# A change to a kernel

A Trainium2 kernel in Tile. Each change is traced through the code before it is run; then its result is given, and at the end why.

## The inputs

From the reference program:

~~~python
D_MODEL = 1024
BATCH = 1
SEQ = 256
DEPTH = 2
GRID_W = 64
CTX_LEN = 256
HEAD_DIM = 128
FNET_GROUPS = 4
FNET_GROUP_DIM = 64
FNET_WIDTH = FNET_GROUPS * FNET_GROUP_DIM
GQA_Q_HEADS = 6
GQA_KV_HEADS = 2
GQA_GROUP = GQA_Q_HEADS // GQA_KV_HEADS
AB_IN_WIDTH = FNET_WIDTH + (GQA_Q_HEADS + 2 * GQA_KV_HEADS) * HEAD_DIM
AB_OUT_WIDTH = FNET_WIDTH + GQA_Q_HEADS * HEAD_DIM
ROPE_THETA = 10000.0
Q_BLOCK = 128
NA_HEADS = 8
NA_WIDTH = NA_HEADS * HEAD_DIM
NA_KH = 8
NA_KW = 16
NA_ROWS_PER_BLOCK = Q_BLOCK // GRID_W
NEG_INF = -1e30
N_EXPERTS = 64
TOP_K = 8
EXPERT_DIM = 256
SHARED_DIM = 256
ROUTE_SCALE = 2.5
MOE_BLOCK = 128
DN_ALPHA = (2 * DEPTH) ** 0.25
DN_BETA = (8 * DEPTH) ** -0.25
N_EVEN = (DEPTH + 1) // 2
N_ODD = DEPTH // 2
LN_EPS = 1e-6
RMS_EPS = 1e-6
kernel_name = "hybrid_fourier_gqa_natten_moe_deepnorm"
_drawn_inputs = setup_inputs
def setup_inputs(seed: int = 0) -> dict:
    key = jax.random.key(seed)
    ks = iter(jax.random.split(key, 32))
    D = D_MODEL
    def nrm(shape, scale):
        return jax.random.normal(next(ks), shape, jnp.float32) * scale
    return {
        "x": nrm((BATCH, SEQ, D), 1.0),
        "c": nrm((BATCH, D), 1.0),
        "ctx": nrm((BATCH, CTX_LEN, D), 1.0),
        "c_ctx": nrm((D,), 1.0),
        "w_mod": nrm((DEPTH, D, 6 * D), 0.5 * D ** -0.5),
        "b_mod": nrm((DEPTH, 6 * D), 0.02),
        "ln1_g": 1.0 + nrm((DEPTH, D), 0.05),
        "ln1_b": nrm((DEPTH, D), 0.02),
        "ln2_g": 1.0 + nrm((DEPTH, D), 0.05),
        "ln2_b": nrm((DEPTH, D), 0.02),
        "ab_w_in": nrm((N_EVEN, D, AB_IN_WIDTH), D ** -0.5),
        "ab_w_fnet": nrm((N_EVEN, FNET_GROUPS, FNET_GROUP_DIM, FNET_GROUP_DIM), FNET_GROUP_DIM ** -0.5),
        "ab_q_norm": 1.0 + nrm((N_EVEN, HEAD_DIM), 0.05),
        "ab_k_norm": 1.0 + nrm((N_EVEN, HEAD_DIM), 0.05),
        "ab_w_out": nrm((N_EVEN, AB_OUT_WIDTH, D), AB_OUT_WIDTH ** -0.5 * DN_BETA),
        "na_w_in": nrm((N_ODD, D, 3 * NA_WIDTH), D ** -0.5),
        "na_rpb": nrm((N_ODD, NA_HEADS, 2 * NA_KH - 1, 2 * NA_KW - 1), 0.5),
        "na_w_out": nrm((N_ODD, NA_WIDTH, D), NA_WIDTH ** -0.5 * DN_BETA),
        "moe_w_router": nrm((DEPTH, D, N_EXPERTS), D ** -0.5),
        "moe_bias": nrm((DEPTH, N_EXPERTS), 0.01),
        "moe_w_gate": nrm((DEPTH, N_EXPERTS, D, EXPERT_DIM), D ** -0.5),
        "moe_w_up": nrm((DEPTH, N_EXPERTS, D, EXPERT_DIM), D ** -0.5),
        "moe_w_down": nrm((DEPTH, N_EXPERTS, EXPERT_DIM, D), EXPERT_DIM ** -0.5 * DN_BETA),
        "sh_w_gate": nrm((DEPTH, D, SHARED_DIM), D ** -0.5),
        "sh_w_up": nrm((DEPTH, D, SHARED_DIM), D ** -0.5),
        "sh_w_down": nrm((DEPTH, SHARED_DIM, D), SHARED_DIM ** -0.5 * DN_BETA),
    }
def setup_inputs(seed=0):
    import zlib
    import numpy as np
    out = dict(_drawn_inputs(seed))
    spreads = {}
    factors = {'ctx': 3.64, 'ab_q_norm': 8.0, 'ab_k_norm': 8.0, 'na_rpb': 8.0}
    for name, (base, spread) in spreads.items():
        noise = np.random.default_rng([zlib.crc32(name.encode()), seed]).standard_normal(out[name].shape)
        drawn = base * np.exp(spread * noise) if base else spread * noise
        out[name] = __import__('jax').numpy.asarray(drawn.astype(out[name].dtype))
    for name, factor in factors.items():
        out[name] = (out[name] * factor).astype(out[name].dtype)
    return out
~~~

## The kernel

This version passes the check below. Parts that the changes do not touch are left out, as marked.

~~~python
import math
from contextlib import ExitStack, nullcontext
from itertools import chain
import numpy as np
import concourse.bass as bass
import concourse.tile as tile
from concourse import mybir
from concourse.bass import ds
from concourse._compat import with_exitstack
F32 = mybir.dt.float32
F32R = mybir.dt.float32r
BF = mybir.dt.bfloat16
I32 = mybir.dt.int32
AF = mybir.ActivationFunctionType
OP = mybir.AluOpType
# ... lines 16 to 18 left out
D = 1024
# ... lines 20 to 22 left out
NJ = 8
# ... lines 24 to 95 left out
def tile_block(ctx: ExitStack, tc: tile.TileContext, I, out):
    nc = tc.nc
    V, A, G, T, S = nc.vector, nc.scalar, nc.gpsimd, nc.tensor, nc.sync
    const = ctx.enter_context(tc.tile_pool(name="const", bufs=1))
    wp = ctx.enter_context(tc.tile_pool(name="wp", bufs=1))
    keep = ctx.enter_context(tc.tile_pool(name="keep", bufs=1))
    pp = ctx.enter_context(tc.tile_pool(name="pp", bufs=8, space=PSUM))
    dp = ctx.enter_context(tc.tile_pool(name="dp", bufs=1, space=DRAM))
    def bank(dt=F32):
        return pp.tile([128, 512], dt, name="bank", tag="bank")
# ... lines 106 to 113 left out
    def k4(shape, name="k4", dt=F32):
        return keep.tile(shape, dt, name=name, tag="k4", bufs=NK4)
    def k2(shape, name="k2", dt=F32):
        return keep.tile(shape, dt, name=name, tag="k2", bufs=5)
    def t8(shape, name="t8", dt=F32R):
        return keep.tile(shape, dt, name=name, tag="t8", bufs=4)
# ... lines 120 to 129 left out
    class Stream:
        def __init__(self, ahead):
            self.items, self.n_load, self.n_work, self.ahead = [], 0, 0, ahead
        def add(self, load, work):
# ... lines 134 to 160 left out
    acc = {}
# ... lines 162 to 168 left out
    G.iota(it, pattern=[[1, 512]], base=-int(FAR), channel_multiplier=0, allow_small_or_imprecise_dtypes=True)
    ib = const.tile([128, 160], BF, name="ib")
    G.iota(ib, pattern=[[1, 160]], base=1, channel_multiplier=0, allow_small_or_imprecise_dtypes=True)
    pid = const.tile([128, 1], F32, name="pid")
    G.iota(pid, pattern=[[1, 1]], base=0, channel_multiplier=1, allow_small_or_imprecise_dtypes=True)
    dif = k2([128, 128], "dif")
    G.iota(dif, pattern=[[1, 128]], base=0, channel_multiplier=-1, allow_small_or_imprecise_dtypes=True)
    ub = const.tile([128, 128], BF, name="ub")
    V.tensor_scalar(ub, dif, 0.0, None, op0=OP.is_gt)
# ... lines 178 to 205 left out
    for l in range(2):
        raw.append(const.tile([128, 7, 2, NJ], F32, name=f"raw{l}"))
        par.append(const.tile([128, 8 + 2 * l, NJ], F32, name=f"par{l}"))
# ... lines 209 to 212 left out
    def busy(n):
        p = bank()
        for _ in range(n):
            T.matmul(p[:, :128], onesf, onesf, start=True, stop=True)
# ... lines 217 to 232 left out
    def mod_columns(l, s, p, wait=False):
        def copy():
            m = k2([128, 512], "mods")
            A.copy(m, p)
            pend_mod.append(lambda: V.reduce_sum(raw[l][:, s // 2, :, (s % 2) * 4:(s % 2) * 4 + 4], group_rows(m), axis=AX.X))
# ... lines 238 to 279 left out
    def mod_stream(st, l, slices, done, alloc=w8, wait=False):
        stt = {}
        def item(s, h):
            def load():
                w = alloc([128, 4, 512])
                S.dma_start(w, mwt[l, :, 4 * h:4 * h + 4, s * 512:s * 512 + 512])
                return w
# ... lines 287 to 294 left out
        def last(w):
# ... lines 296 to 346 left out
    def rsqrt(y, v, t):
        V.tensor_scalar(t.bitcast(I32), v.bitcast(I32), 1, None, op0=OP.arith_shift_right)
        V.tensor_scalar(y.bitcast(I32), t.bitcast(I32), -1.0, float(0x5f3759df - 2 ** 31), op0=OP.mult, op1=OP.add)
        V.tensor_scalar(v, v, 0.5, None, op0=OP.mult)
        for _ in range(3):
            V.tensor_mul(t, y, y)
            V.tensor_mul(t, t, v)
            V.scalar_tensor_tensor(y, t, 1.5, y, op0=OP.subtract, op1=OP.mult)
    class Stats:
        def __init__(self, pool, n, bufs=1):
            self.mv = pool.tile([128, n, 2], F32, name="mv", tag=f"mv{n}", bufs=bufs)
            self.rs = pool.tile([128, 3, n], F32, name="rs", tag=f"rs{n}", bufs=bufs)
            self.pool, self.n = pool, n
        def of(self, xs, root=False):
            for t, x in enumerate(xs):
                st = self.pool.tile([128, 2, 6], F32, name="st", tag="st", bufs=2)
                for k in range(2):
                    V.bn_stats(st[:, k], x[:, k * 512:k * 512 + 512])
                V.bn_aggr(self.mv[:, t], st.rearrange("p a b -> p (a b)"))
            y, v, t = [self.rs[:, k] for k in range(3)]
            V.tensor_scalar(v, self.mv[:, :, 1], EPS, None, op0=OP.add)
            if root:
                A.activation(t, self.mv[:, :, 1], AF.Sqrt, bias=epst)
                V.reciprocal(y, t)
                V.tensor_mul(t, y, y)
                V.scalar_tensor_tensor(t, t, -0.5, v, op0=OP.mult, op1=OP.mult)
                self.last = V.scalar_tensor_tensor(y, t, 1.5, y, op0=OP.add, op1=OP.mult)
            else:
                rsqrt(y, v, t)
            return self
        def __getitem__(self, t):
            return self.mv[:, t, 0:1], self.rs[:, 0, t:t + 1]
    def softmax(p, nk, mixp, scale, bias=None):
# ... lines 380 to 384 left out
        V.tensor_scalar(mx[:, 1:2], mx[:, 0:1], -scale, None, op0=OP.mult)
        A.activation(ps[:, :nk], p[:, :nk], AF.Exp, bias=mx[:, 1:2], scale=scale, accum_out=mx[:, 2:3])
        V.reciprocal(mx[:, 3:4], mx[:, 2:3])
        V.tensor_scalar(ps[:, :nk], ps[:, :nk], mx[:, 3:4], None, op0=OP.mult)
        return ps
    def transpose_P(ps, nk, PT, q0):
# ... lines 391 to 394 left out
        order["PT"] = A.copy(PT[:, :n, q0:q0 + 128], p[:, :nk].rearrange("p (n q) -> p n q", q=128))
    order = {}
    def behind():
        return tc.issue_after(order["PT"].ins) if "PT" in order else nullcontext()
    def w_parts(shape, src, eng=V):
        wh, wl = k4(shape, "wh", F32R), k4(shape, "wl", F32R)
        order["parts"] = split(wh, wl, src, eng)
        return wh, wl
    ready_parts = {}
    def prefetch(w, jj, eng=V):
        if (id(w), jj) not in ready_parts:
            ready_parts[id(w), jj] = w_parts([128, 2, 512], two(w, jj), eng)
    def project(w, out_mm, tick, n=4, eng=V, nxt=None, within=None):
        ps = [bank() for _ in range(n)]
        for jj in range(0, NJ, 2):
            prefetch(w, jj, eng)
            wh, wl = ready_parts.pop((id(w), jj))
            if nxt:
                if jj + 2 < NJ:
                    prefetch(w, jj + 2, eng)
                elif nxt() is not None:
                    prefetch(nxt(), 0, eng)
# ... lines 417 to 424 left out
        def f(p, i, j, wh, wl):
            sl = slice(i * 128, i * 128 + 128)
            mm3(p, h(0, j, sl), h(1, j, sl), wh, wl, j == 0, j == NJ - 1)
        return f
    def channel_major(h, n):
        def f(p, i, j, wh, wl):
            c = slice(i * 128, i * 128 + 128)
            xh, xl = h(0, j, slice(0, n)), h(1, j, slice(0, n))
            mm3(p[:, :n], wh[:, c], wl[:, c], xh, xl, j == 0, j == NJ - 1)
# ... lines 434 to 438 left out
    def w_out_split(store, n, q, w):
        if q == 0:
            store[n] = [halves("wo", F32R) for _ in range(2)]
        hi, lo = [two(o, 2 * q) for o in store[n]]
        split(hi, lo, w, G)
    def mixer_ab(mp, st):
# ... lines 445 to 450 left out
        xt.extend(load_x(t) for t in range(4))
# ... lines 452 to 456 left out
        def mod_quarter(k):
            p = bank()
            for h_, w in enumerate(wm.pop(k)):
                if k == 0:
                    busy((10, 5)[h_])
                mod_mm(p, w.rearrange("p j s n -> p j (s n)"), range(4 * h_, 4 * h_ + 4))
            m = k2([128, 512], "mods")
            with tc.issue_after(order["parts"][0].ins) if k else nullcontext():
                A.copy(m, p)
            def later():
                q = group_rows(m)
                for a in range(2):
                    order["quarter"] = V.reduce_sum(raw[0][:, a, :, 2 * k:2 * k + 2], q[:, :, 2 * a:2 * a + 2], axis=AX.X)
                mod_affine(0, slice(2 * k, 2 * k + 2))
            pend_mod.append(later)
        mod_quarter(0)
        prefetch(ws[2], 0)
        busy(3)
# ... lines 475 to 479 left out
        busy(6)
        gn = mp.tile([128, 2, 128], F32, name="gn")
        for q, nm in enumerate(("ab_q_norm", "ab_k_norm")):
            ap = I[nm][0]
            G.dma_start(gn[:, q], bass.AP(tensor=ap.tensor, offset=ap.offset, ap=[[0, 128], [1, 128]]))
        cs = k2([128, 2, 2, 128], "cs")
        with tc.issue_after(order["quarter"].ins):
            V.memset(cs[:, 0, 0, 0:1], 0.0)
        G.dma_start(cs, I["rope"].rearrange("(t p) k d -> p t k d", p=128))
        cg = k4([128, 2, 2, 2, 128], "cg")
        gsw = gn.rearrange("p q (h a i) -> p q h a i", h=2, a=2)
        for t in range(2):
            G.tensor_mul(cg[:, t, 0], gn, cs[:, t, 0:1].to_broadcast([128, 2, 128]))
            for q in range(2):
                d = cg[:, t, 1, q].rearrange("p (h a i) -> p h a i", h=2, a=2)
                c_ = cs[:, t, 1].rearrange("p (h a i) -> p h a i", h=2, a=2)
                for a in range(2):
                    G.tensor_mul(d[:, :, a], gsw[:, q, :, 1 - a], c_[:, :, a])
# ... lines 498 to 500 left out
        qkT = [k4([128, 2, 512], "qkT") for _ in range(4)]
        vf = [k4([128, 4, 256], "vf") for _ in range(2)]
        def heads(x, s, q, h0):
            n = 2
            x = x.rearrange("p t (h d) -> p t h d", d=128)
            t1, t2 = [k2([128, 2, n, 128], "tt") for _ in range(2)]
            rr = mp.tile([128, 3, 4], F32, name="rr", tag="rr", bufs=6)
            r0, r1, r2 = [rr[:, k, :2 * n] for k in range(3)]
            for t in range(2):
                for k in range(n):
                    A.activation(t1[:, t, k], x[:, t, k], AF.Square, accum_out=rr[:, 1, t * n + k:t * n + k + 1])
            V.tensor_scalar(r1, r1, 1.0 / HD, EPS, op0=OP.mult, op1=OP.add)
# ... lines 513 to 526 left out
            def later():
# ... lines 528 to 531 left out
                A.copy(qkT[h0 // 2][:, :, s * 256:s * 256 + 256], p.rearrange("p (h q) -> p h q", h=2))
            return later
        def part(n, steps, within=None):
# ... lines 535 to 537 left out
            pj = [k4([128, 2, 512], "pj") for _ in range(2)] if nh == 4 else k4([128, 4, 256], "pj")
            xs = pj if nh == 4 else [pj[:, 0:2], pj[:, 2:4]]
            for t in range(4):
                A.copy(xs[t // 2][:, t % 2], ps[t][:, c0:c0 + nh * 128])
                if n == 0:
                    A.copy(vf[0][:, t], ps[t][:, :256])
                elif n == 2:
                    A.copy(vf[1][:, t], ps[t][:, 256:])
            return [lambda k=k, o=o: heads(xs[k][:, :, o * 128:o * 128 + 256], k, int(n == 2), (0, 2, 6)[n] + o)
                    for k in range(2) for o in range(0, nh, 2)]
        def fourier_0():
# ... lines 549 to 554 left out
            for hf in range(2):
                A.activation(bd[64 * hf:64 * hf + 64, :, :, 64 * hf:64 * hf + 64],
# ... lines 557 to 559 left out
        def fourier_a(gp):
            ab[gp] = k4([128, 2, 2, 256], "ab")
            for s in range(2):
# ... lines 563 to 565 left out
                A.copy(ab[gp][:, :, s, :], p.rearrange("p (k n) -> p k n", k=2))
# ... lines 567 to 578 left out
        def attend(h, s, t, ps):
            n = 4 if s == 0 else 2
            if t == 0:
                PTs[0] = k4([128, 4, 256], "PT")
# ... lines 583 to 595 left out
        def attention(extra):
            sms, late = {}, None
            for i in range(len(units) + 3):
# ... lines 599 to 603 left out
                if late:
                    late()
                late = None
                if 2 <= i < len(units) + 2:
                    late = attend(*units[i - 2], sms.pop(i - 2))
# ... lines 609 to 639 left out
        def pre(fs, k, out):
            return lambda: out.append(fs[k]())
# ... lines 642 to 646 left out
        xt.clear()
        l0 = loads(0)
        lq = part(1, steps(l0[0] + [pre(lk, 0, o1)], [pre(lk, 1, o1)] + l0[1], [run(o1, 0)] + l0[2], [run(o1, 1)] + l0[3]))
        yh, yl = [[t8([128, 4, 512], "yT") for _ in range(2)] for _ in range(2)]
        lq[0], lq[1] = (lambda f: lambda: o2.append(f()))(lq[0]), lq[1]
# ... lines 652 to 654 left out
        lq0 = part(0, steps([pre(lq, 1, o2)], [run(o2, 0), pre(lq, 2, o2)], [lambda: next(att), run(o2, 1), pre(lq, 3, o2)],
                            [lambda: next(att), run(o2, 2)]))
        o3.append(lq0[0]())
        o3.append(lq0[1]())
        fc = k4([128, 1024], "fc")
        dft = fc[:, 0:1024].rearrange("p (t n) -> p t n", t=2)
        cw = k4([128, 1024], "cw")
# ... lines 662 to 665 left out
        zero = k4([128, D], "zero")
        G.memset(zero, 0.0)
# ... lines 668 to 670 left out
        G.dma_start(cd, I["dftc"].rearrange("k a b -> a k b"))
        G.dma_start(wf, I["ab_w_fnet"][0].rearrange("g a b -> a g b"))
        G.memset(bd, 0.0)
        ex.update({2: [run(o2, 3)], 5: [fourier_0], 7: [o3[0], o3[1]], 8: [lambda: fourier_a(0)], 10: [lambda: fourier_b(0)],
                   12: [lambda: fourier_a(1)], 14: [lambda: fourier_b(1)]})
        at = [9 + 6 * n + 2 * q - (q > 1) for n in range(2) for q in range(4)]
# ... lines 677 to 679 left out
        def out_split(k):
            w_out_split(wo, k // 4, k % 4, wl_.pop(k))
            if k + 3 < 8:
                out_load(k + 3)
        for k in range(8):
            if k < 3:
                ex.setdefault(5 + k, []).append(lambda k=k: out_load(k))
            ex.setdefault(at[k], []).append(lambda k=k: out_split(k))
        for _ in att:
            pass
        return (lambda q, j, sl: (yh, yl)[q][j // 4][:, j % 4, sl]), wo
    na = {}
    def preload_na():
        W = I["na_w_in"][0].rearrange("(j p) n -> p j n", p=128)
        def load(c):
            w = halves()
            for h in range(2):
# ... lines 697 to 713 stand in the diff
        st = Stream(2)
        mod_stream(st, 1, range(6, 12), mod_rows,
                   lambda shape: mp.tile(shape, F32, name="mh", tag="mh", bufs=2))
        bt = []
        for t in range(2):
            b = w8([128, 8, 256], name="bias")
            S.dma_start(b, I["na_bias"][t])
            bt.append(b)
# ... lines 722 to 727 left out
        def fill(n, steps):
            steps = iter(steps)
            tick = lambda: next(steps)()
            qT[n] = k4([128, 4, 256], "qT")
            ps = project(na[n], channel_major(h, 256), tick, nxt=lambda: na[2 + n])
            del na[n]
            for i in range(4):
                A.activation(qT[n][:, i], ps[i][:, :256], AF.Copy, scale=SCALE)
            kv[n] = [w8([128, 4, 512], "kv") for _ in range(2)]
            ps = project(na[2 + n], channel_major(h, 512), tick, nxt=lambda: na[4 + n])
            del na[2 + n]
            for i in range(4):
                A.copy(kv[n][0][:, i], ps[i])
            if n == 0:
                na[3] = load(3)
            ps = project(na[4 + n], token_major(h), tick, nxt=lambda: na.get(1))
            del na[4 + n]
            for i in range(4):
                A.copy(kv[n][1][:, i], ps[i])
            if n == 0:
                na[5] = load(5)
# ... lines 749 to 753 left out
        def attend(n, hh, t, ps):
            PT = k4([128, 4, 128], "PT")
            transpose_P(ps, 512, PT, 0)
            def later():
# ... lines 758 to 761 left out
                A.copy(yT[n][:, hh, t * 128:t * 128 + 128], p[:, :128])
            return later
        def attention(units):
            sms, late = {}, None
            for i in range(len(units) + 3):
                if i < len(units):
                    with behind():
                        sms[i] = score(*units[i])
                if late:
                    late()
                late = None
# ... lines 773 to 789 stand in the diff
            for s, jj in a:
                turn(s, jj)
        tail = lambda: next(g, None)
        with tc.issue_after(last[0].ins), tc.issue_after(last[1].ins):
            fill(0, [lambda: turns((0, 2), (0, 3)), lambda: None, lambda: turns((1, 0), (1, 1)),
                     lambda: turns((1, 2), (1, 3))] + [st.tick] * 8)
        del xt[2:]
        yT.extend(k4([128, 4, 256], "yT") for _ in range(2))
# ... lines 798 to 801 left out
        for _ in g:
            pass
# ... lines 804 to 810 left out
        for n in range(2):
            wo.append(halves())
# ... lines 813 to 820 left out
        order.clear()
# ... lines 822 to 826 left out
        def out_of(t, mp, mid):
            pools.append(mp)
# ... lines 829 to 834 left out
            for i, a_ in enumerate(todo):
                if i == 4:
                    mid()
# ... lines 838 to 840 left out
                if 1 < i < 6:
                    with tc.issue_after(order_rows[1].ins):
                        next(aff, None)
            if t:
                for c_ in (kv, qT, bt, yT, wo):
                    c_.clear()
            return pos_.pop(t)
        return out_of
    def norm_h2(l, t, ps, rw_, mp):
        g1, A2, B2, lg, lb = rw_
        if l == 0 and t < 3:
            xt.append(load_x(t + 1))
        x = xt[t]
        for n in range(2):
# ... lines 855 to 857 left out
            V.scalar_tensor_tensor(x[:, sl], x[:, sl], ALPHA, tmp, op0=OP.mult, op1=OP.add)
        mu, rs = Stats(mp, 1, 2).of([x])[0]
        hp = t8([128, NJ, 128], "hp", F32) if l == 0 and t == 3 else k4([128, NJ, 128], "hp")
        hv, bv = hp.rearrange("t j p -> t p j"), B2.rearrange("t (p j) -> t p j", j=NJ)
        for n in range(2 if l == 0 else 1):
            sl, pl_ = (slice(n * 512, n * 512 + 512), slice(n * 64, n * 64 + 64)) if l == 0 else (slice(0, D), slice(0, 128))
            h2 = ps[n] if l == 0 else k4([128, D], "h2")
            V.scalar_tensor_tensor(h2, x[:, sl], mu, A2[:, sl], op0=OP.subtract, op1=OP.mult)
            last = V.scalar_tensor_tensor(hv[:, pl_], h2.rearrange("t (p j) -> t p j", j=NJ), rs, bv[:, pl_],
                                          op0=OP.mult, op1=OP.add)
        G.dma_start(h2d[t * 128:t * 128 + 128, :], hp.rearrange("t j p -> t (j p)"))
        def affine():
            with tc.issue_after(last.ins):
                V.scalar_tensor_tensor(x, x, mu, lg, op0=OP.subtract, op1=OP.mult)
                V.scalar_tensor_tensor(x, x, rs, lb, op0=OP.mult, op1=OP.add)
            if l == 0:
                G.dma_start(xd[t * 128:t * 128 + 128, :], x)
        return hp, affine
    def transpose_h2(hp):
        hT = k4([128, NJ, 128], "h2T")
        for q in range(2):
            p = bank()
            for j in range(4):
                T.transpose(p[:, j * 128:j * 128 + 128], hp[:, q * 4 + j], ident)
            A.copy(hT[:, q * 4:q * 4 + 4], p.rearrange("p (j q) -> p j q", j=4))
# ... lines 883 to 889 stand in the diff
        def load_gu(e, hs=(0, 1)):
            w = [w8([128, NJ, FF]) for _ in hs]
            for h, o in zip(hs, w):
                S.dma_start(o, I[("moe_w_gate", "moe_w_up")[h]][l, e].rearrange("o (p j) n -> p (o j) n", j=NJ))
            return w
        def load_dn(d_ap, tile=w8):
            w = tile([128, 2, D])
            S.dma_start(w, d_ap.rearrange("o (p j) n -> p (o j) n", j=2))
            return w
        def expert_dn(c, e):
# ... lines 900 to 902 left out
            wd = [k4([128, D], "dn"), mp.tile([128, D], F32, name="dnx")]
# ... lines 904 to 907 left out
        def experts(cs):
# ... lines 909 to 912 left out
            for h in range(2):
                for c, e in zip(new, es):
                    have[c][0].extend(load_gu(e, (h,)))
            for c, e in zip(new, es):
                have[c][1] = early.pop(c, None) or expert_dn(c, e)
# ... lines 918 to 926 left out
        for nm in ("sh_w_gate", "sh_w_up"):
            w = w8([128, NJ, FF])
            S.dma_start(w, I[nm][l].rearrange("(p j) n -> p j n", j=NJ))
            sh.append(w)
# ... lines 931 to 934 left out
        def route(t, hp):
            if l and t:
                busy(4)
            h2T.append(transpose_h2(hp))
            if l:
                h2p[t] = [k4([128, NJ, 128], "h2p", F32R) for _ in range(2)]
                A.copy(h2p[t][0], hp)
                G.tensor_sub(h2p[t][1], hp, h2p[t][0].bitcast(F32))
# ... lines 943 to 947 left out
            A.activation(sg, p[:, :NE], AF.Sigmoid)
# ... lines 949 to 956 left out
            V.scalar_tensor_tensor(sg, sg, 1.0, M[:, t], op0=OP.mult, op1=OP.mult, accum_out=ss[:, 0:1])
            V.reciprocal(ss[:, 1:2], ss[:, 0:1])
            V.tensor_scalar(sg, sg, ss[:, 1:2], RSCALE, op0=OP.mult, op1=OP.mult)
# ... lines 960 to 962 left out
        def route_T(t):
            p = bank()
            T.transpose(p[:NE, :128], sgs.pop(t), ident)
            A.copy(wT[:, t], p[:NE, :128])
# ... lines 967 to 972 left out
        G.memset(wt, 0.0)
        for t in range(nt):
            V.tensor_copy(wt[:, t, :NE, 3], pid.to_broadcast([128, NE]))
            G.memset(wt[:, t, :NE, 4], t * 128.0 - FAR)
        def running(dst, m, lo=0, hi=NE):
# ... lines 978 to 983 left out
            V.scalar_tensor_tensor(dst[:, :, lo:hi], p[:, :nt * NE].rearrange("p (t e) -> p t e", t=nt)[:, :, lo:hi],
                                   1.0, m[:, :, lo:hi], op0=OP.add, op1=OP.mult)
# ... lines 986 to 990 left out
        def ranks():
# ... lines 992 to 995 left out
            V.scalar_tensor_tensor(rk[:, 0:1], p[:NE, 0:1], rkc[l][:, 0:1], rkc[l][:, 1:2], op0=OP.mult, op1=OP.add)
# ... lines 997 to 1028 left out
        def token_index(i_, t_, e_):
            V.tensor_scalar(e_, t_, 0.0, pid[:t_.shape[0]], op0=OP.is_equal, op1=OP.mult)
            V.scalar_tensor_tensor(i_, t_, FAR, e_, op0=OP.add, op1=OP.add)
        def slot_info(sl, w_, t_, i_):
            V.reduce_sum(w_, sl[:, :, 0:3], axis=AX.X)
            V.tensor_add(t_, sl[:, :, 3], sl[:, :, 4])
            if l:
                V.tensor_scalar(i_, t_, FAR, None, op0=OP.add)
# ... lines 1037 to 1045 left out
        def slots(j0, j1):
# ... lines 1047 to 1049 left out
            def marks(j):
                ohs[j] = []
                for t in range(nt):
# ... lines 1053 to 1056 left out
                    ohs[j].append(oh)
# ... lines 1058 to 1069 left out
            for j in range(j0, j1):
# ... lines 1071 to 1076 left out
                for t, oh in enumerate(ohs.pop(j)):
# ... lines 1078 to 1088 left out
        def act(p, w):
            a = mp.tile([128, FF], F32, name="a", tag="k1", bufs=4)
            s = mp.tile([128, FF], F32, name="s", tag="k1", bufs=4)
            order["act"] = A.activation(s, p[:, :FF], AF.Silu)
            V.scalar_tensor_tensor(a, s, w, p[:, FF:], op0=OP.mult, op1=OP.mult)
            return a
        def act_sigmoid(p):
            a = mp.tile([128, FF], F32, name="a", tag="k1", bufs=4)
            s = mp.tile([128, FF], F32, name="s", tag="k1", bufs=4)
            A.activation(s, p[:, :FF], AF.Sigmoid)
# ... lines 1099 to 1101 left out
        def act_T(a, passes):
# ... lines 1103 to 1106 left out
            if passes == 4:
                aT = mp.tile([128, 2, 128], F32, name="aT", tag="k1", bufs=4)
                A.copy(aT, src)
# ... lines 1110 to 1115 left out
        def segments(segs):
# ... lines 1117 to 1119 left out
            for k, (c, lane, m, off) in enumerate(segs):
                w = 2 if all(sg_[1] % 2 == 0 and sg_[2] % 2 == 0 for sg_ in segs) else 1
                for i in range(lane, lane + m, w):
                    out.append((k, slice(32 * i, 32 * (i + w)), {"tile_position": (0, 32 * i)}))
            return out
        def gate_up(xT, ws, segs, mid=lambda: None):
            p = bank()
            for q in range(2):
# ... lines 1128 to 1131 left out
                if q == 0:
                    mid()
            return p
        def down(aT, ws, segs):
            ps = []
            for n in range(2):
# ... lines 1138 to 1143 left out
                ps.append(p)
            return ps
        def gu_parts(w, k):
            shape = [128, 4, FF]
            if k == 2:
                p = t8([128, 2] + shape[1:], "parts")
                wh, wl = p[:, 0], p[:, 1]
            else:
                wh, wl = k4(shape, "wh", F32R), k4(shape, "wl", F32R)
# ... lines 1153 to 1163 left out
        def down3(aT, w):
            ps = [bank(), bank()]
            for j in range(2):
                wh, wl = w_parts([128, D], w[1][:, j, :], V)
# ... lines 1168 to 1171 left out
        def shared_expert(t):
# ... lines 1173 to 1180 left out
            if l and t == 0:
                busy(6)
            aT = act_T(a, 4)
            yield
            acc[t] = k4([128, D], f"acc{t}")
            for n, p in enumerate(down(aT, [shared], [0])):
                V.tensor_copy(acc[t][:, n * 512:n * 512 + 512], p)
            yield
        if l == 0:
            xgs = [k4([128, D], f"xg{i}") for i in range(2)]
            for x in xgs:
                V.memset(x, 0.0)
        def both(xs, j0, xT):
            for k in range(2):
# ... lines 1195 to 1206 stand in the diff
                    return V.tensor_add(acc[t][:, r], acc[t][:, r], p)
                tmp = k2([128, 512], "tmp")
                V.tensor_mul(tmp, p, g2s[0][:, r])
                (G if l and r.start else V).tensor_add(xt[t][:, r], xt[t][:, r], tmp)
            return add_x
        def add_g2(t, r, p):
            V.tensor_add(xt[t][:, r], xt[t][:, r], p)
        def gather(x, idx_col):
            G.indirect_dma_start(out=x, out_offset=None, in_=h2d[:n2, :],
                                 in_offset=bass.IndirectOffsetOnAxis(ap=idx_col, axis=0),
                                 bounds_check=n2 - 1, oob_is_err=False)
        def slots_T(x, passes):
            if passes == 3:
                xT = [k4([128, NJ, 128], "xT", F32R) for _ in range(2)]
            else:
                xT = k4([128, NJ, 128], "xT")
            parts = [lambda j, sl, x=x: x[:, j, sl] for x in (xT if passes == 3 else [xT])]
            yield parts if passes == 3 else parts[0]
            for q in range(2):
# ... lines 1226 to 1231 left out
                else:
                    A.copy(xT[:, q * 4:q * 4 + 4], src)
                yield
        def gather_mm(j0):
# ... lines 1236 to 1242 left out
            xT = [k4([128, 4, 256], "xT") for _ in range(2)]
            n = len(two) * 128
            yield xT
            for q in range(4):
# ... lines 1247 to 1253 left out
                A.copy(xT[q // 2][:, q % 2 * 2:q % 2 * 2 + 2, :n],
# ... lines 1255 to 1261 left out
        def place(ps, t_col, times=None, ss=None):
            yy = t8([128, 2, D], "yy")
# ... lines 1264 to 1271 left out
        def send(j, ps):
            y = t8([128, D], "yd", F32)
            A.copy(y[:, :512], ps[0])
            V.tensor_copy(y[:, 512:], ps[1])
            for k, (c, lane, m, off) in enumerate(jobs[j]):
                i_ = (idx2 if k else idx)[:32 * m, j:j + 1]
                G.indirect_dma_start(out=accd[k][:, :], out_offset=bass.IndirectOffsetOnAxis(ap=i_, axis=0),
                                     in_=y[32 * lane:32 * (lane + m)], in_offset=None, compute_op=OP.add)
        def fetch(t):
            for a in accd:
                y = k4([128, D], "ad")
                G.dma_start(y, a[t * 128:t * 128 + 128, :])
                V.tensor_add(acc[t], acc[t], y)
        add = {0: lambda t, r, p: V.tensor_add(acc[t][:, r], acc[t][:, r], p)}
        def scatter(grp, order=[(t, n) for t in range(nt) for n in range(2)]):
            for t, n in order:
# ... lines 1288 to 1293 left out
                add[0](t, r, p)
# ... lines 1295 to 1299 left out
        def overflow():
# ... lines 1301 to 1315 left out
            V.tensor_scalar(rk[:, 4:5], p[:NE, 0:1], -FAR, None, op0=OP.add)
# ... lines 1317 to 1329 left out
            V.tensor_scalar(nbase, it[:, :MAXB], FAR, None, op0=OP.add)
            V.tensor_sub(nbase, nbase, p[:, 128:128 + MAXB])
            V.tensor_scalar(nbase, nbase, 128.0, None, op0=OP.mult)
            yield
        def root_table():
            with tc.issue_after(order["act"].ins):
                A.activation(warm, epst, AF.Sqrt)
        def last_job(j, sc, g2, add_x):
# ... lines 1338 to 1340 left out
            for h in range(2):
                for w, e in zip(wgu, es):
                    w.extend(load_gu(e, (h,)))
            wd = [w8([128, 2, D]) for _ in es]
# ... lines 1345 to 1348 left out
            xT = xs.pop(j)
            ss = tokens(tok[:, j:j + 1])
            def two_pieces():
                next(sc)
                next(sc)
            p = gate_up(xT, [[w] for w in wgu], segs, two_pieces)
            for _ in sc:
                pass
# ... lines 1357 to 1359 left out
            add[0] = add_g2
            for _ in scatter([place(ps, None, g2, ss)], [(t, n) for n in range(2) for t in range(nt)]):
                pass
            add[0] = add_x
        def overflow_blocks():
            n_blk = nc.values_load(nbk[0:1, 0:1], min_val=0, max_val=MAXB)
            with tc.For_i(0, n_blk) as i:
# ... lines 1367 to 1372 left out
                V.tensor_scalar(pc, opos[:, :, r].rearrange("p t o -> p (t o)"), nbase[:, ds(i, 1)], None,
                                op0=OP.subtract)
                wc = mp.tile([128, nt, 5], BF, name="wc", tag="wc")
                V.tensor_copy(wc, wt[:, :, r, :].rearrange("p t o k -> p t (o k)"))
                p = bank()
                for t in range(nt):
                    oh = mp.tile([128, 128], BF, name="oh", tag="oh", bufs=2 * nt)
                    V.tensor_scalar(oh, ib[:, :128], pc[:, t:t + 1], None, op0=OP.is_equal)
                    T.matmul(p[:, :5], oh, wc[:, t, :], start=t == 0, stop=t == nt - 1)
                w1 = mp.tile([128, 1], F32, name="w1", tag="w1")
                t1 = mp.tile([128, 1], F32, name="tk1", tag="tk1")
                i1 = mp.tile([128, 1], I32, name="i1", tag="i1")
# ... lines 1385 to 1391 stand in the diff
                xT = next(tr)
                for _ in tr:
                    pass
                p = gate_up(xT, [w], [0])
                for _ in scatter([place(down(act_mul(p, w1, 4), [w], [0]), t1)]):
                    pass
                stats()
        passes = []
        for sg_ in jobs:
            passes.append(3 if l == 0 and len(sg_) == 1 and len(passes) > 2 else 4)
        grp, sc = [], iter(())
        over = overflow()
        LA = 3 if l == 0 else 2
        with tc.manual_schedule(engines={mybir.EngineType.SP, mybir.EngineType.PE}):
            hps, h2p, have = {}, {}, {}
            def static(c):
                have[c] = [load_gu(slice(c, c + 1)), load_dn(I["moe_w_down"][l, c:c + 1], lambda shape: t8(shape, "dn", F32))]
# ... lines 1409 to 1413 left out
            def route_step(t):
                if t not in routes:
                    routes[t] = route(t, hps.pop(t))
                next(routes[t])
            lag = 2 if l == 0 else 1
            if l == 0:
                xt.append(load_x(0))
            for t in range(nt):
                if t % 2 == 0:
                    rw_ = [modrow(l, nm, t // 2) for nm in ("g1", "A2", "B2")] + lgb
                ps = out_of(t, mp, (lambda: route_step(t - lag)) if t >= lag else lambda: None)
# ... lines 1425 to 1446 left out
            if l == 0:
# ... lines 1448 to 1471 left out
                for _ in tr:
                    pass
                next(rank)
                sh_step(3)
            else:
# ... lines 1477 to 1490 left out
                for _ in gm:
                    pass
# ... lines 1493 to 1495 left out
            for j in range(njob - l):
# ... lines 1497 to 1500 left out
                if j == njob - 1:
                    g2s = [modrow(l, "g2", s) for s in range(nt // 2)]
                    for t in range(nt):
                        xt[t] = k4([128, D], f"xr{t}")
                        S.dma_start(xt[t], xd[t * 128:t * 128 + 128, :])
# ... lines 1506 to 1509 left out
                xT = xs.pop(j)
# ... lines 1511 to 1513 left out
                if j == njob - 1:
                    for _ in sc:
                        pass
                    pre()
                p = pre_p.pop(j, None) or (gate_up3(xT, ws[0]) if passes[j] == 3 else gate_up(xT, ws, segs))
                if l and j == 0:
                    pre_p[1] = gate_up(xs[1], [have[sg_[0]] for sg_ in jobs[1]], jobs[1])
                a = act(p, wsl[:, j:j + 1])
# ... lines 1522 to 1527 stand in the diff
                        sh_step(1)
                        slots_until(3)
                        gm = gather_mm(2)
                        both(xs, 2, next(gm))
                        for _ in gm:
                            pass
                        experts((NS, NS + 1))
                        pre_p[2] = gate_up(xs[2], [have[sg_[0]] for sg_ in jobs[2]], jobs[2])
# ... lines 1536 to 1544 left out
                for _ in range(n_piece // 2):
                    next(sc, None)
# ... lines 1547 to 1551 left out
                for _ in range(n_piece - n_piece // 2):
                    next(sc, None)
                ps = down3(aT, ws[0]) if passes[j] == 3 else down(aT, ws, segs)
                if j == 0:
                    for _ in rank:
                        pass
# ... lines 1558 to 1564 left out
                if l and j == njob - 2:
                    for _ in sc:
                        pass
                    add_x = add[0] = fold(g2s)
                if j in sent:
                    send(j, ps)
                else:
                    grp.append(place(ps, tok[:, j:j + 1]))
# ... lines 1573 to 1575 left out
                if len(grp) >= n_grp or j >= njob - 2:
                    for _ in sc:
                        pass
                    sc, grp = scatter(grp), []
            if l:
                last_job(njob - 1, sc, g2s[0], add_x)
                stats()
            else:
# ... lines 1584 to 1599 stand in the diff
        g2c.clear()
    def normalize(st, xs):
        for t, x in enumerate(xs):
            mu, rs = st[t]
            V.tensor_scalar(x, x, mu, rs, op0=OP.subtract, op1=OP.mult)
    def ln2_affine0():
        lg, lb = rows(I["ln2_g"][0], 128), rows(I["ln2_b"][0], 128)
        yield
        for t in range(2):
            V.tensor_mul(xt[t], xt[t], lg)
            yield
            V.tensor_add(xt[t], xt[t], lb)
            yield
    def finish1(st, lg, lb):
        def part(t, r):
            mu, rs = st[t]
            x = xt[t][:, r]
            V.scalar_tensor_tensor(x, x, mu, lg[:, r], op0=OP.subtract, op1=OP.mult)
            return V.scalar_tensor_tensor(x, x, rs, lb[:, r], op0=OP.mult, op1=OP.add)
        nm = const.tile([128, 1], F32, name="nm1")
        mu, rs = st[1]
        x = xt[1][:, 512:]
        V.tensor_scalar(nm, mu, rs, -1.0, op0=OP.mult, op1=OP.mult)
        A.activation(x, x, AF.Identity, bias=nm, scale=rs)
        G.tensor_mul(x, x, lg[:, 512:])
        G.tensor_add(x, x, lb[:, 512:])
        with tc.issue_after(part(0, slice(0, D)).ins):
            S.dma_start(out[0, 0:128, :], xt[0])
            part(1, slice(0, 512))
        S.dma_start(out[0, 128:256, :], xt[1])
    st = Stream(3)
    xt = []
    mix0 = ExitStack()
    mp = mix0.enter_context(tc.tile_pool(name="mix0", bufs=1))
# ... lines 1634 to 1637 left out
    def out0(t, mp, mid):
        ps = [bank(), bank()]
        sl = slice(t * 128, t * 128 + 128)
        for j in range(NJ):
            if j == 6:
                mid()
            for n in range(2):
                mm3(ps[n], yT(0, j, sl), yT(1, j, sl), row(wo[n][0], j), row(wo[n][1], j), j == 0, j == NJ - 1)
# ... lines 1646 to 1652 stand in the diff
    with tc.tile_pool(name="moe1", bufs=1) as mp:
        st, lgb = moe(1, out1, 2, mp)
        finish1(st, *lgb)
def _shape_constants():
    c = {}
    for l, pl in enumerate(PLANS):
        cols = np.zeros((128, 2, NE), np.float32)
        cols[:, 0] = pl.rank
# ... lines 1661 to 1663 left out
        for j, segs in enumerate(pl.jobs):
            c0 = min(s[0] for s in segs)
            for col, lane, n, _ in segs:
# ... lines 1667 to 1686 left out
def _head(a):
    h = np.zeros((128, 384), np.float32)
    h[:, 0:128] = np.eye(128)
    for l, parts in enumerate(([a["c"][0], a["c_ctx"], a["b_mod"][0], a["ln1_g"][0], a["ln1_b"][0]],
                               [a["b_mod"][1], a["ln1_g"][1], a["ln1_b"][1], a["ln2_g"][0], a["ln2_b"][0]])):
        h[:80, 128 + l * 128:256 + l * 128] = np.concatenate(parts).reshape(80, 128)
    return h
def _bias_layout(rpb):
# ... lines 1695 to 1699 left out
    rs = np.clip(qr - kh // 2, 0, rows - kh)
    cs = np.clip(qc - kw // 2, 0, cols - kw)
    ok = ((qr[None, :] >= rs[:, None]) & (qr[None, :] < rs[:, None] + kh)
# ... lines 1703 to 1709 left out
def kernel(**inputs):
# ... lines 1711 to 1717 left out
    arrays, I = {}, {}
    for n, a in host.items():
        arrays[f"in_{n}_dram"] = a
        I[n] = nc.dram_tensor(f"in_{n}_dram", a.shape, mybir.dt.from_np(a.dtype), kind="ExternalInput").ap()
    out = nc.dram_tensor("out_0_dram", (1, NTOK, D), F32, kind="ExternalOutput").ap()
# ... lines 1723 to 1726 left out
~~~

## The check

Each version is built for the chip and then run in the instruction-level simulator with its race detector on. The run must end, and the outputs must be finite and agree with the reference within bounds. A version can fail by a data race, a semaphore race, a deadlock, NaN or inf, wrong values, a read of memory that it has not written, or a refusal by the build. The simulator fills memory that was never written with NaN and refuses most reads of bytes that still belong to an earlier tile. Tile gives a tile its slot at its first write; tiles of one tag take their slots in the order in which the code first writes them, while other ready work may be reordered; a deadlock over slots is found when the kernel is built.

## Change 1, to the kernel above

~~~diff
--- before.py
+++ after.py
@@ -697,17 +697,18 @@
                 S.dma_start(w[h], W[:, 4 * h:4 * h + 4, c * 512:c * 512 + 512])
             return w
         na["load"] = load
+        na[0] = load(0)
         m = [halves() for _ in range(2)]
         for s in range(2):
             for h in range(2):
                 S.dma_start(m[s][h], mwt[1, :, 4 * h:4 * h + 4, 2048 + s * 512:2560 + s * 512])
-        na[0] = load(0)
         na["mod"] = m
     def mods_na():
         m = na.pop("mod")
         for s in range(2):
             mod_slice(1, 4 + s, m[s])
         mod_flush()
+        busy(14)
     def mixer_na(mp):
         load = na.pop("load")
         na[2], na[4], na[1] = load(2), load(4), load(1)
@@ -773,17 +774,16 @@
                 if 2 <= i < len(units) + 2:
                     late = attend(*units[i - 2], sms.pop(i - 2))
                 yield
-        busy(3)
         for jj in range(2):
             last = turn(0, jj)
-        busy(3)
-        prefetch(na[0], 0)
+        busy(10)
         with tc.issue_after(last[0].ins), tc.issue_after(last[1].ins):
+            prefetch(na[0], 2)
+            ahead = order["parts"][1]
+            prefetch(na[0], 4, G)
+        with tc.issue_after(ahead.ins):
             fold_ctx()
-            prefetch(na[0], 2)
-            prefetch(na[0], 4, G)
-        with tc.issue_after(last[1].ins):
-            normalize(Stats(mp, 2).of(xt[2:]), xt[2:])
+            normalize(Stats(mp, 2).of(xt[2:], True), xt[2:])
         order.clear()
         g = attention([(0, hh, t) for hh in range(4) for t in range(2)])
         def turns(*a):
@@ -883,7 +883,7 @@
         return hT
     h2d = dp.tile([512, D], F32, name="h2d")
     xd = dp.tile([512, D], F32, name="xd")
-    def moe(l, out_of, nt, mp, pre=lambda: None, post=lambda: None):
+    def moe(l, out_of, nt, mp, pre=lambda: None, mid=lambda: None, post=lambda: None):
         n2 = nt * 128
         pl = PLANS[l]
         NS = pl.ahead
@@ -1195,12 +1195,18 @@
                 xs[j0 + k] = lambda j, sl, k=k: xT[j // 4][:, j % 4, k * 128 + sl.start:k * 128 + sl.stop]
         after = []
         x_stats = Stats(mp, 2)
+        xn = []
         def stats():
             x_stats.of(xt[0:2], True)
+            if l == 0:
+                xn.extend(k4([128, D], "xn") for _ in range(2 - len(xn)))
+                for t in range(2):
+                    mu, rs = x_stats[t]
+                    order["xn"] = V.tensor_scalar(xn[t], xt[t], mu, rs, op0=OP.subtract, op1=OP.mult)
         def fold(g2s):
             for t in range(2):
                 V.tensor_mul(acc[t], acc[t], g2s[0])
-                V.tensor_add(xt[t], xt[t], acc[t])
+                order["fold"] = V.tensor_add(xt[t], xt[t], acc[t])
             g2c.extend(g2s[1:])
             def add_x(t, r, p):
                 if t > 1:
@@ -1385,7 +1391,7 @@
                 sl1 = mp.tile([128, 1, 5], F32, name="sl1", tag="sl1")
                 V.tensor_copy(sl1[:, 0], p[:, :5])
                 slot_info(sl1, w1, t1, i1)
-                x1 = k4([128, D], "x1")
+                x1 = t8([128, D], "x1", F32)
                 V.memset(x1, 0.0)
                 gather(x1, i1)
                 tr = slots_T(x1, 4)
@@ -1522,6 +1528,8 @@
                 if j == njob - 1:
                     root_table()
                     add[0] = fold(g2s)
+                    with tc.issue_after(order["fold"].ins):
+                        mid()
                 if l:
                     if j == 0:
                         next(rank)
@@ -1584,16 +1592,23 @@
                 for _ in range(4):
                     next(sc)
                 stats()
-                with tc.issue_after(x_stats.last.ins):
-                    for _ in sc:
-                        pass
+                add_x = add[0]
+                add[0] = lambda t, r, p: late.append(lambda: V.tensor_add(acc[t][:, r], acc[t][:, r], p))
+                for _ in sc:
+                    pass
+                add[0] = add_x
             if l:
                 after.extend(spread(lnc[:, k]) for k in range(2))
             post()
         overflow_blocks()
+        if l == 0:
+            xt[:2] = xn
         return x_stats, after
-    g2c = []
+    g2c, late = [], []
     def fold_ctx():
+        for f in late:
+            f()
+        late.clear()
         for t in (2, 3):
             V.tensor_mul(acc[t], acc[t], g2c[0])
             V.tensor_add(xt[t], xt[t], acc[t])
@@ -1646,7 +1661,7 @@
         return ps
     mix0.close()
     with tc.tile_pool(name="moe0", bufs=1) as mp:
-        normalize(moe(0, out0, 4, mp, preload_na, mods_na)[0], xt[:2])
+        moe(0, out0, 4, mp, preload_na, lambda: prefetch(na[0], 0), mods_na)
     with tc.tile_pool(name="mix1", bufs=1) as mp:
         with tc.manual_schedule(engines={mybir.EngineType.SP, mybir.EngineType.PE}):
             out1 = mixer_na(mp)
~~~

### Trace

1. The hunks, in order.
- `preload_na`: `na[0] = load(0)` moves ahead of the four `m` loads (big weight slots, SP queue).
- `mods_na`: adds `busy(14)`, one bank.
- `mixer_na`: `prefetch(na[0], 0)` leaves, and `busy(10)` replaces two `busy(3)`. Prefetches 2 and 4 come first, `fold_ctx` and the ctx normalize follow under `issue_after(ahead.ins)`, and `Stats.of` gets `True`.
- `moe` signature: new `mid`.
- `stats()`: for l == 0 two k4 tiles `xn` get the normalized `xt[0:2]`. `fold` records `order["fold"]`.
- Overflow body: `x1` moves from k4 to t8.
- Last job: `mid()` after fold.
- Layer 0 tail: remaining scatter adds are queued in `late`, and `add[0]` is restored.
- After `overflow_blocks()`, `xt[:2] = xn`. `fold_ctx` runs `late`. The call site drops `normalize`.

2. Names. The call `moe(0, out0, 4, mp, preload_na, lambda: prefetch(na[0], 0), mods_na)` binds pre, mid and post in signature order. The layer 1 call leaves the defaults. `gate_up` and `out_of` have their own `mid` parameters, which do not touch moe's. `late` is created by `g2c, late = [], []` in the block before either user runs. `add_x = add[0]` in the l == 0 branch reads what `add[0] = fold(g2s)` stored at j == njob - 1, so it is the function from fold.

3. Does `na[0]` exist at `mid()`? At j == njob - 1, `pre()` runs before gate-up, and `preload_na` sets `na[0]`. `mid()` comes after `act` and the fold. Its key `(id(na[0]), 0)` is later popped by `project` in `fill(0)` on the same list object, which `na` keeps alive until `del na[n]`. The data dependence from the DMA to the split is a tile dependence that Tile tracks.

4. Could the new V split wait for a slot that only later work frees? `load(0)` takes two tiles of [128, 4, 512]. It was fifth and sixth of six and is now first and second, so it needs fewer freed slots than before. If the last job uses three passes, `down3` writes k4 parts after those of `mid`, so a cycle would need `na[0]` to wait on the last job's own down weights. Being first of the six loads works against that. The number of big slots stands in left-out lines, so no exact count follows.

5. k4 pressure. At the layer 0 tail the printed holders are `xt` 4, acc[2:4] 2, g2 rows 2, parts 2 and xn 2, giving 12. The loop body adds `xT` 1, while `x1` moved out. Earlier in the last job the count is xr 4, acc 4, g2 2, `xT` up to 2, parts 2, and up to 2 for `down3` parts. acc[0] and acc[1] have their last read in fold. `NK4` is not printed. Mixer 0 alone takes qkT 4, vf 2, cg, fc, cw, zero, ab, PT and more, though not all live at once, so no lower bound on the pool follows. No overflow is shown, though this stays an uncounted risk.

6. t8 in the loop body. There are four slots. `x1` is [128, D] F32, 4 KiB, against [128, 2, D] yy at 8 KiB, so the slot size does not grow. `x1` is last read by the transposes, and then `place` takes one yy, so at most two are live. Every byte is written by `V.memset(x1, 0.0)` before the gather. Its dtype F32 suits the fp32 transpose with `ident`.

7. Late adds, run by hand. The default order is (0,0),(0,1),(1,0),(1,1),(2,0),(2,1),(3,0),(3,1). Four `next(sc)` reach `xt[0:2]` through `add_x`. Had one of those remained, the passing `stats()` would already have been early. The remaining four pieces call the queueing lambda. Its `t, r, p` are parameters of each call, so the inner closures keep distinct values. The targets are acc[2] and acc[3], as `if t > 1: return V.tensor_add(acc[t]...)` did.

8. Banks. Four stay held from the last scatter until `fold_ctx`, out of eight. `mods_na` needs about two plus one for `busy(14)`, so at most seven. The loop body's largest simultaneous need is two for `down`, plus one or two neighbours. Scatter pieces are consumed one by one by `add_x`. The first `turn`s and `busy(10)` share the other four, and each is evacuated without `fold_ctx`. Does any of those consumers sit behind the late adds? `fold_ctx` is ordered only after `ahead`, the V split of part 2, and that split depends on `na[0]` data and on `last`. The `last` splits come from turn(0, jj), which reads `xn`. No line makes a turn read xt[2:] before the fold. The chain runs one way.

9. Do the held banks keep their data across `For_i`? A tile live past the loop keeps its slot, because its release depends on all accessors, the late add included. Other matmuls with `start=True` clear written-bits only in their own bank, as the Trainium skill's PSUM page says of the zero region, and only bits, not data. A VectorE read ignores the bits. These groups are complete by then.

10. Arithmetic of the late adds with overflow. The loop body adds to acc[2:4] directly through the restored `add_x`, and the queued sums arrive after. Only summation order changes. `fold_ctx` empties `late` before multiplying by `g2c[0]`, so all terms get g2.

11. `xn` with overflow. `stats()` in the loop finds `len(xn)` equal to 2, allocates nothing, and rewrites both tiles from the raw `xt`, which the loop updates with `add_x`. With zero trips the first values stand. The old code normalized in place once after the loop, so the results agree. `xt[:2] = xn` follows the loop, and `ln2_affine0` reads `xt[t]` later. `xn` is in `keep`, so closing moe0 does not free it.

12. The `root=True` stats: Sqrt with bias `epst`, a reciprocal, then one Newton step, already used for x_stats. `self.mv` is written by `bn_aggr` first. `ahead = order["parts"][1]` is taken right after the V prefetch of part 2, before the G prefetch replaces the entry. `split` returns an indexable pair, as `order["parts"][0].ins` shows.

13. Removing `issue_after(x_stats.last.ins)` drops a scheduling edge, not a data wait. `busy(14)` writes a fresh bank from constants and nothing reads it.

14. Weighing. No certain fault appears. The riskiest access is the read of four PSUM banks after a dynamic loop, closed by the release rule and the four remaining banks. The residual risk is a slot deadlock in k4 or banks through counts in left-out lines. The version is expected to pass.

Verdict before the run: it passes the check (chance of passing: 77 in 100).

### Result

The version deadlocked.

~~~text
DeadlockException: Deadlock detected!
Tile bank_9471 (needed by I-9429, BassTileLoopBlock from kernel.py::1372) is waiting for a slot of tag 'bank' (without tag= or offset=, a tile's tag is its name) of pool 'pp' (bufs=8); only 4 of that tag's slots are held (by bank_9353, bank_9356, bank_9359, bank_9362), but this control-flow block can't start until as many are free as its body uses.
If the tiles on a line above must be live at the same time, raise bufs= for their tag or give some of them another tag.
  line 1738, in kernel: with tile.TileContext(nc) as tc:
~~~

## Trying a fix

The message says that the block of line 1372, the `For_i` of `overflow_blocks`, waits for `bank` slots: tag `bank` has bufs=8, four are held, and the body uses more than the other four. Where the body uses none of the held tiles, as with the four banks here, a block starts only when its whole need is free. The holders are most likely the scatter pieces (2,0), (2,1), (3,0), (3,1). `late.append(...)` only queues their `V.tensor_add`, and `fold_ctx`, traced after the loop, runs it. So the loop waits for releases that stand behind the loop. The queueing lambda, with its drain in `fold_ctx`, set this off. The four banks must have their last read before the block. Draining just before `overflow_blocks()` supplies that and leaves the adds written behind `stats()` and `mods_na`. More bufs cannot help, since PSUM has eight banks.

~~~diff
--- before.py
+++ after.py
@@ -1601,4 +1601,6 @@
                 after.extend(spread(lnc[:, k]) for k in range(2))
             post()
+        while late:
+            late.pop(0)()
         overflow_blocks()
         if l == 0:
@@ -1607,7 +1609,4 @@
     g2c, late = [], []
     def fold_ctx():
-        for f in late:
-            f()
-        late.clear()
         for t in (2, 3):
             V.tensor_mul(acc[t], acc[t], g2c[0])
~~~

The four adds now precede the loop and need only finished matmuls and `acc[2:4]`, so all eight banks can come free before the block starts. Their sums land before `fold_ctx` multiplies by `g2c[0]`, and layer 1 finds `late` empty. Four held banks during `mods_na` are unchanged from the version that was scheduled up to the loop. The remaining risk is a second shortage after the loop, in k4 with `xn` and the early parts, whose `NK4` is not printed. Chance of passing: 82 in 100.

The patched version passed the check.

The run confirms that the loop block can start once the queued adds are written before `overflow_blocks()`; the patched version was not run on a chip. That the queue holds exactly four adds fits the four banks in the message, but lines of `scatter` are left out, so the printed code alone does not show it. The patch cures the fault for the check. It gives up moving the layer 0 tail's adds to `acc[2:4]` past the loop into `fold_ctx`, but leaves them written after `stats()` and `post()`. The remaining hunks passed together, and no run tested one alone.

## Why change 1 failed

The rule that decides the case comes from the message: where its body uses none of the held tiles, a control-flow block cannot start until as many slots of a tag are free as its body uses. A tile written before the loop whose last read has to come after it, as here the queued adds to `acc[2:4]`, which the loop body updates too, therefore takes its slot away from the whole body. Before the change, `for _ in sc: pass` stood ahead of `overflow_blocks()` and added each piece straight to `acc[t]`, so no scatter piece's bank waited for a reader beyond the loop.

On a chip. The build stops while the instructions are being ordered, so no program exists and nothing reaches a chip.

The trace in hindsight. Step 8 went wrong. It saw that "Four banks stay held from the last scatter until `fold_ctx`" and then sized the loop by "two for `down`, plus one or two neighbours", and took the other four banks to be enough for the block to start.

By the message, the body uses more than the four free slots. Whether that number is the most slots in use at once or comes from all the body's tiles, the message does not show. The printed lines take `p = bank()` for the slot info, a bank in `gate_up` and, by the trace's own count, two in `down`. That is already four. The transposes of `slots_T` and `act_T` and the scatter pieces stand partly in left-out lines and likely take more.

Step 9 treated the loop crossing as a question of data surviving. Step 14 named the right access but closed it with "the release rule and the four remaining banks"; the release rule is what keeps the four slots away from the loop. Step 8's "The chain runs one way" followed the mixer's dependences and left out the loop's own wait for slots.

To carry over. When a change defers the last use of tiles, in PSUM or in SBUF, past a dynamic loop or another control-flow block, add the tag's slots still held at the block's entry to those that its body uses. Where the body uses none of the held tiles, as with the four banks here, the sum must not exceed the tag's bufs, because the block then starts only when as many slots are free as its body uses.
